# A change to a kernel

A Trainium2 kernel in raw Bass. Each change is traced through the code before it is run; then its result is given, and at the end why.

## The inputs

From the reference program:

~~~python
D_MODEL = 1024
BATCH = 1
SEQ = 256
DEPTH = 2
ROPE_THETA = 500000.0
NORM_EPS = 1e-6
LN_EPS = 1e-5
Q_BLOCK = 128
N_EVEN = (DEPTH + 1) // 2
N_ODD = DEPTH // 2
A_WIDTH = D_MODEL // 2
A_QK_DIM = 64
A_HEADS = A_WIDTH // (2 * A_QK_DIM)
A_V_DIM = 2 * A_QK_DIM
A_ROT = A_QK_DIM // 4
B_WIDTH = D_MODEL // 2
B_GROUPS = 4
B_GROUP_CH = B_WIDTH // B_GROUPS
B_CHUNK = 128
EVEN_IN = 3 * A_WIDTH + 2 * B_WIDTH
C_WIDTH = D_MODEL // 2
C_WINDOWS = (2, 4, 8, 16)
C_GROUPS = len(C_WINDOWS)
C_GROUP_CH = C_WIDTH // C_GROUPS
D_HEADS = 8
D_NOPE = 64
D_ROPE = 32
D_V = 64
D_Q_RANK = 384
D_KV_RANK = 256
D_WIDTH = D_HEADS * D_V
ODD_IN = C_WIDTH + D_Q_RANK + D_KV_RANK + D_ROPE
FFN_DENSE = 2816
N_EXPERTS = 8
TOP_K = 2
FFN_EXPERT = 3584
kernel_name = "hybrid_diffattn_sgu_pool_mla_moe"
~~~

The reference program's inputs, by name, type and shape:

~~~text
x: float32 [1, 256, 1024]
norm_mix_even: float32 [1, 1024]
w_in_even: float32 [1, 1024, 2560]
lam_q1: float32 [1, 64]
lam_k1: float32 [1, 64]
lam_q2: float32 [1, 64]
lam_k2: float32 [1, 64]
subln_g: float32 [1, 128]
sgu_ln_g: float32 [1, 512]
sgu_ln_b: float32 [1, 512]
sgu_w: float32 [1, 4, 128, 128]
sgu_b: float32 [1, 4, 128]
w_out_even: float32 [1, 1024, 1024]
norm_ffn_even: float32 [1, 1024]
ffn_wg: float32 [1, 1024, 2816]
ffn_wu: float32 [1, 1024, 2816]
ffn_wd: float32 [1, 2816, 1024]
norm_mix_odd: float32 [1, 1024]
w_in_odd: float32 [1, 1024, 1184]
pool_w: float32 [1, 4, 128, 128]
pool_scale: float32 [1, 512]
q_norm_g: float32 [1, 384]
w_uq: float32 [1, 384, 768]
kv_norm_g: float32 [1, 256]
w_ukv: float32 [1, 256, 1024]
w_out_odd: float32 [1, 1024, 1024]
norm_ffn_odd: float32 [1, 1024]
router: float32 [1, 1024, 8]
moe_wg: float32 [1, 8, 1024, 3584]
moe_wu: float32 [1, 8, 1024, 3584]
moe_wd: float32 [1, 8, 3584, 1024]
final_norm: float32 [1024]
~~~

## The kernel

This version passes the check below. Parts that the changes do not touch are left out, as marked.

~~~python
import math
from contextlib import ExitStack
import numpy as np
import concourse.bass as bass
from concourse import mybir
F32 = mybir.dt.float32
F32R = mybir.dt.float32r
I32 = mybir.dt.int32
ALU = mybir.AluOpType
ACT = mybir.ActivationFunctionType
AX = mybir.AxisListType
P = 128
D = 1024
S = 256
T = S // P
# ... lines 16 to 25 left out
NE, FE = 8, 3584
FB = FE // 512
SLOTS = P
EXTRA = 2 * S // (SLOTS + 1)
ITEMS = NE + EXTRA
# ... lines 31 to 70 left out
def trunk(nc, A, consts_d, bands_d, out):
    units, groups = [], {}
    def add(name, src, shape, quantum):
# ... lines 74 to 76 left out
    def add_out(name, w):
        rows = w[512 * (name == "oe"):512 * (name == "oe") + 512, :].rearrange("(c p) n -> p c n", p=P)
# ... lines 79 to 90 left out
    def add_down(f):
        w = widths[f]
        rows = A["ffn_wd"][0][512 * f:512 * f + w, :].rearrange("(c p) n -> p c n", p=P)
# ... lines 94 to 116 left out
    Q1 = units[-1].first + units[-1].quanta
    quanta = [(u, k) for u, unit in enumerate(units) for k in range(unit.quanta)]
    RING1, RING2, NQ = 4, 7, 4
    ORDER = []
    for f in range(FB):
        ORDER += [("gate", f), ("up", f)]
        if f:
            ORDER.append(("down", f - 1))
# ... lines 125 to 132 stand in the diff
    for name, k in (("mix_even", 4), ("sgu_w", 1), ("qk_a", 8), ("mixed", 2), ("p0_a", 1), ("ob", 2),
                    ("p1_a", 2), ("oa", 2), ("ffn", 4), ("rrow", 1), ("mix_odd", 4), ("cq", 2), ("ckv", 1), ("qk_d", 8),
                    ("pooled", 4), ("p0_d", 2), ("poolout", 4), ("p1_d", 4), ("od", 2), ("router", 4), ("prefix", 1)):
        fills[name] = n
# ... lines 137 to 147 left out
    with ExitStack() as ctx:
        def sbuf(name, shape, dt=F32, on=ctx):
            return on.enter_context(nc.sbuf_tensor(name, [P] + list(shape), dt))
        def sem(name):
            return ctx.enter_context(nc.semaphore(name))
# ... lines 153 to 159 left out
        gate_of = sbuf("gate_of", [T, ITEMS])
        active = ctx.enter_context(nc.sbuf_tensor("active", [1, ITEMS + 1], I32))
        expert = ctx.enter_context(nc.sbuf_tensor("expert", [1, ITEMS], I32))
        xn = sbuf("xn", [T, D])
# ... lines 164 to 167 left out
        tokens = sbuf("tokens", [T, D])
        xg_rows = sbuf("xg_rows", [D])
        y_hi = sbuf("y_hi", [D], F32R)
        gain = sbuf("gain", [D])
        gcol = sbuf("gcol", [40])
        rw = sbuf("rw", [KC, NE])
# ... lines 174 to 180 stand in the diff
        kT = sbuf("kT", [MAPS, S], on=even)
        e = sbuf("e", [MAPS, S], on=even)
        eT = sbuf("eT", [T, MAPS, P], on=even)
# ... lines 184 to 220 left out
        gate = sbuf("gate", [T, NE], on=route)
        gtmp = sbuf("gtmp", [T, NE], on=route)
        place = sbuf("place", [T, NE], on=route)
        over = sbuf("over", [4, NE], on=route)
        wts = sbuf("wts", [T, 4], on=route)
        rows = sbuf("rows", [T, ITEMS], on=route)
        valid = sbuf("valid", [T, ITEMS], on=route)
# ... lines 228 to 230 left out
        hT_hi = sbuf("hT_hi", [2, 4, P], F32R)
        hT_lo = sbuf("hT_lo", [2, 4, P], F32R)
        y_lo = sbuf("y_lo", [D], F32R)
        pick = sbuf("pick", [T, SLOTS])
        pickT = sbuf("pickT", [S], F32R)
# ... lines 236 to 241 stand in the diff
        pooledT = qf[:, :, :, :].rearrange("p t m d -> p (t m d)")[:, 0:4 * S].rearrange("p (g s) -> p g s", g=4)
        qf_junk = qf[:, :, :, :].rearrange("p t m d -> p t (m d)")
        ps = ctx.enter_context(nc.psum_tensor("ps", [P, 8, 512], F32))
        flat = ps[:, :, :].rearrange("p b n -> p (b n)")
        xs = nc.dram_tensor("xs", (ITEMS + 1, P, D), F32, kind="Internal").ap()
        def st(name, k=0, n=None):
            at, w = dict(SSQ=(0, 8), MS=(8, 8), ROOT=(16, 8), NEGMAX=(24, 8), ESUM=(32, 8), MAX=(40, 8), EINV=(48, 8),
                         SUM=(56, 2), NEGMU=(58, 2), VSQ=(60, 2), LDOT=(62, 2), LEXP=(64, 2), NLAM=(66, 1), TMP=(67, 1),
                         JUNK=(68, 1), MARK=(69, 1), LEFT=(70, 1), NEGMAX1=(72, 8), ESUM1=(80, 8),
                         EINV1=(88, 8), RSTD=(96, 2), LNBIAS=(98, 2), RSTDQK=(100, 4),
                         SUBC=(104, 1), TABLE=(105, 1))[name]
            return stats[:, at + k:at + k + (w if n is None else n)]
# ... lines 254 to 256 left out
        ident = con("ident")
        def slot(s):
            return ring_a[:, s] if s < RING1 else ring_b[:, s - RING1]
        ident_in, const_in, x_in, lead_gain_in, grow_in, gain_in, even_in, bands_in, odd_in, rw_in = map(sem, (
            "ident_in", "const_in", "x_in", "lead_gain_in", "grow_in", "gain_in", "even_in", "bands_in", "odd_in", "rw_in"))
        loaded = [sem(f"loaded{s}") for s in range(RING2)]
        first_in = [sem(f"first_in{k}") for k in range(units[0].quanta - 1)]
        hi_done, lo_done, q_used = sem("hi_done"), sem("lo_done"), sem("q_used")
        t_ready = [sem("t_ready0"), sem("t_ready1")]
        t_free = [sem("t_free0"), sem("t_free1")]
        t_head, evacuated, kv_first = map(sem, ("t_head", "evacuated", "kv_first"))
        lead_gain_turned, lead_gain_done, gains_turned, gains_done = map(sem, (
            "lead_gain_turned", "lead_gain_done", "gains_turned", "gains_done"))
        ssq_done, ms_done, root_done, rstd_done = map(sem, ("ssq_done", "ms_done", "root_done", "rstd_done"))
        dve_chain = sem("dve_chain")
        lam_dot, lam_exp, roped = sem("lam_dot"), sem("lam_exp"), sem("roped")
        mu_done, vsq_done, ln_ready, ln_step, ln_applied = map(sem, (
            "mu_done", "vsq_done", "ln_ready", "ln_step", "ln_applied"))
        sgu_masked, ob_done, oa_done, od_done = map(sem, ("sgu_masked", "ob_done", "oa_done", "od_done"))
        scored, sc_read, negmax, exped, combined, o_ready = map(sem, (
            "scored", "sc_read", "negmax", "exped", "combined", "o_ready"))
        diag_done, row_done, fgate = sem("diag_done"), sem("row_done"), sem("fgate")
        fsilu, fmul, f_head, f_done, down_added = map(sem, ("fsilu", "fmul", "f_head", "f_done", "down_added"))
        kpe_done = sem("kpe_done")
        h_done = sem("h_done")
        logits_done, top_done, top_exp, sel_done, routed = map(sem, (
            "logits_done", "top_done", "top_exp", "sel_done", "routed"))
        rwg_done = sem("rwg_done")
# ... lines 285 to 296 stand in the diff
        def emptied(k):
            return t_free[k % 2], k // 2 + 1
        def fbank(k):
# ... lines 300 to 302 left out
        def _(sp):
            sp.dma_start(table[:, 0:P], consts_d[:, 0:P]).then_inc(ident_in, 16)
            for t in range(T):
                sp.dma_start(h[:, t, :], A["x"][0].rearrange("(t p) d -> p t d", p=P)[:, t]).then_inc(x_in, 16)
# ... lines 307 to 312 left out
            sp.dma_start(table[:, P:CONSTS], consts_d[:, P:CONSTS]).then_inc(const_in, 16)
            for u, unit in enumerate(units):
                if u == 0:
                    continue
                if u >= RING1:
                    before = units[u - RING1]
                    sp.wait_ge(lo_done, before.first + before.quanta)
                sp.dma_start(slot(u % RING1)[:, 0:unit.size].rearrange("p (c n) -> p c n", c=unit.shape[0]),
                             unit.src).then_inc(loaded[u % RING1], 16)
# ... lines 322 to 326 left out
            def load(j, i, ex, wait=True):
                kind, f = ORDER[j]
                if wait:
                    sp.wait_ge(lo_done, Q1 + QI * i + 4 * (j - RING2 + 1))
                c = 4 if kind == "down" else KC
                sp.dma_start(slot(j % RING2).rearrange("p (c n) -> p c n", c=c), source(kind, f, ex)).then_inc(
                    loaded[j % RING2], 16)
            for j in range(RING2):
                if j < RING1:
                    last = units[U1 - RING1 + j]
                    sp.wait_ge(lo_done, last.first + last.quanta)
                elif j == RING1:
                    sp.wait_ge(h_done, 4)
                load(j, 0, 0, wait=False)
            def load_tokens(n):
# ... lines 342 to 365 stand in the diff
            sp.wait_ge(stored, 16 * T)
        @block.gpsimd
        def _(pool):
# ... lines 369 to 386 left out
            for t in range(T):
                vg = proj[:, t, 2048:2560]
                pool.tensor_scalar(vg, vg, st("ROOT", t, 1), st("LNBIAS", t, 1), ALU.mult, ALU.add).then_inc(ln_step, 1)
# ... lines 390 to 392 left out
                pool.tensor_tensor(vg, vg, gain[:, 512:1024], ALU.add).then_inc(ln_applied, 1)
# ... lines 394 to 402 left out
            pool.dma_start(xs.rearrange("n p d -> p n d"), zeros[:, :].rearrange("p (u d) -> p u d", u=1).to_broadcast(
                [P, ITEMS + 1, D])).then_inc(xs_cleared, 16)
# ... lines 405 to 407 left out
            pool.wait_ge(rows_done, 1)
            for t in range(T):
                for n in range(2):
# ... lines 411 to 416 stand in the diff
            heads_made = [0]
            copy = nc.scalar.activation
            for name in GCOLS:
# ... lines 420 to 423 left out
            def hi_upto(n):
                while split[0] < min(n, Q1):
# ... lines 426 to 432 left out
                    if q >= NQ:
                        act.wait_ge(q_used, q - NQ + 1)
                    copy(w_hi[:, q % NQ, 0:w], slot(u % RING1)[:, k * w:(k + 1) * w], ACT.Copy).then_inc(hi_done, 1)
                    split[0] += 1
            def norm_sums(srcs, junk):
                for c, src in enumerate(srcs):
                    copy(junk[c], src, ACT.Square, accum_out=st("SSQ", c, 1)).then_inc(ssq_done, 1)
            def half_sums(half, tiles=range(T)):
                for t in tiles:
                    cols = slice(512 * half, 512 * half + 512)
                    copy(xn[:, t, cols], h[:, t, cols], ACT.Square,
                         accum_out=st("SSQ", 2 * half + t, 1)).then_inc(ssq_done, 1)
            def root(n, w, at=0):
                act.wait_ge(ms_done, n)
                copy(st("ROOT", at, w), st("MS", at, w), ACT.Sqrt).then_inc(root_done, 1)
# ... lines 448 to 464 left out
            def evac(k, dst, src):
                act.wait_ge(*filled(k))
                copy(dst, src, ACT.Copy).then_inc(t_free[k % 2], 1)
# ... lines 468 to 640 left out
            act.wait_ge(q_used, end("pool"))
# ... lines 642 to 649 left out
            for f in range(4):
# ... lines 651 to 654 left out
                copy(xt_hi[:, f, :], ps[:, 6 + k % 2, 0:256], ACT.Copy, scale=pool_s[:, f:f + 1]).then_inc(t_head, 1)
# ... lines 656 to 679 left out
            copy(wts[:, :, 1:2], wts[:, :, 0:1], ACT.Exp).then_inc(top_exp, 1)
            assert split[0] == Q1
            def expert_head(i, q):
                j, k = q // 4, q % 4
                if k == 0:
                    fills_before = U1 // RING1 if j % RING2 < RING1 else 0
                    act.wait_ge(loaded[j % RING2], 16 * (fills_before + UI // RING2 * i + j // RING2 + 1))
                act.wait_ge(q_used, Q1 + QI * i + q - NQ + 1)
                nc.scalar.activation(w_hi[:, (Q1 + q) % NQ, 0:1024], slot(j % RING2)[:, 1024 * k:1024 * k + 1024],
                                     ACT.Copy).then_inc(hi_done, 1)
            def gathered_heads(n):
# ... lines 691 to 746 stand in the diff
            chain = [0]
            split = [0]
            v = nc.vector
            def link(ins):
                chain[0] += 1
                ins.then_inc(dve_chain, 1)
                dve.wait_ge(dve_chain, chain[0])
            def lo_upto(n):
                while split[0] < min(n, Q1):
# ... lines 756 to 759 left out
                    v.tensor_tensor(w_lo[:, q % NQ, 0:w], slot(u % RING1)[:, k * w:(k + 1) * w],
                                    w_hi[:, q % NQ, 0:w].bitcast(F32), ALU.subtract).then_inc(lo_done, 1)
                    split[0] += 1
            ssq = [0]
            roots = [0]
            heads_seen = [0]
            def mean_eps(w, width, eps=NORM_EPS, src="SSQ"):
                v.tensor_scalar(st("MS", 0, w), st(src, 0, w), 1.0 / width, eps, ALU.mult, ALU.add).then_inc(ms_done, 1)
# ... lines 768 to 771 left out
            def rstd(halves=True):
                ssq[0] += 4 if halves else 2
                dve.wait_ge(ssq_done, ssq[0])
                if halves:
                    link(v.tensor_tensor(st("SSQ", 0, 2), st("SSQ", 0, 2), st("SSQ", 2, 2), ALU.add))
# ... lines 777 to 1084 left out
            v.tensor_tensor(rwg[:, :, :], rw[:, :, :], gcol[:, GCOLS["norm_ffn_odd"]:GCOLS["norm_ffn_odd"] + KC].rearrange(
                "p (c u) -> p c u", u=1).to_broadcast([P, KC, NE]), ALU.mult).then_inc(rwg_done, 1)
# ... lines 1087 to 1095 left out
            for half in range(2):
                cols = slice(512 * half, 512 * half + 512)
# ... lines 1098 to 1118 left out
            link(v.tensor_tensor(flat1, flat1, flat2, ALU.add))
            link(v.reduce_sum(rank[:, :, :], cmp1[:, :, :, :], AX.X))
            v.tensor_scalar(sel[:, :, :], rank[:, :, :], 2.0, None, ALU.is_lt).then_inc(sel_done, 1)
            for half in range(2):
                cols = slice(512 * half, 512 * half + 512)
# ... lines 1124 to 1131 stand in the diff
            dve.wait_ge(*filled(k))
            v.tensor_copy(over[:, 2, :], ps[:, 6 + k % 2, 16:24])
            link(v.tensor_scalar(place[:, :, :], ps[:, 6 + k % 2, 0:T * NE].rearrange("p (t n) -> p t n", t=T), 1.0, None,
                                 ALU.add))
            link(v.tensor_tensor(place[:, :, :], place[:, :, :], sel[:, :, :], ALU.mult))
            link(v.tensor_scalar(slot_of[:, :, 0:NE], place[:, :, :], -1.0, None, ALU.add))
# ... lines 1138 to 1148 left out
            def extras():
# ... lines 1150 to 1153 left out
                v.tensor_scalar(place[:, :, :], slot_of[:, :, 0:NE], -float(SLOTS), None, ALU.add)
                one = cmp2[:, 0, 0:EXTRA, :]
                nth = con("iota8")[:, 0:EXTRA].rearrange("p (x u) -> p x u", u=1).to_broadcast([P, EXTRA, NE])
                link(v.tensor_tensor(one, over[:, 1, :].rearrange("p (u b) -> p u b", u=1).to_broadcast([P, EXTRA, NE]),
                                     nth, ALU.is_equal))
                link(v.tensor_tensor(one, one, o_row.to_broadcast([P, EXTRA, NE]), ALU.mult))
# ... lines 1160 to 1167 stand in the diff
                        row = src[:, t, :].rearrange("p (u b) -> p u b", u=1).to_broadcast([P, EXTRA, NE])
                        ins = v.tensor_tensor(cmp1[:, t, 0:EXTRA, :], row, one, ALU.mult)
                    link(ins)
                    link(v.reduce_sum(dst[:, :, NE:ITEMS], cmp1[:, :, 0:EXTRA, :], AX.X))
                v.memset(st("JUNK"), 0.0).then_inc(routed, 1)
                dve.wait_ge(routed, 1)
            def token_rows():
                slots = slot_of[:, :, 0:ITEMS]
                v.tensor_scalar(valid[:, :, :], slots, 0.0, None, ALU.is_ge)
                link(v.tensor_scalar(rows[:, :, :], slots, float(SLOTS), None, ALU.is_lt))
                link(v.tensor_tensor(valid[:, :, :], valid[:, :, :], rows[:, :, :], ALU.mult))
                nth = con("iota")[:, 0:ITEMS].rearrange("p (u n) -> p u n", u=1).to_broadcast([P, T, ITEMS])
                v.scalar_tensor_tensor(out=rows[:, :, :], in0=nth, scalar=float(SLOTS), in1=slots, op0=ALU.mult, op1=ALU.add)
                used = over[:, 3, 0:EXTRA].rearrange("p (u n) -> p u n", u=1).to_broadcast([P, T, EXTRA])
                link(v.tensor_tensor(valid[:, :, NE:ITEMS], valid[:, :, NE:ITEMS], used, ALU.mult))
                link(v.scalar_tensor_tensor(out=rows[:, :, :], in0=rows[:, :, :], scalar=1.0, in1=valid[:, :, :], op0=ALU.add,
                                            op1=ALU.mult))
                for t in range(T):
                    v.reduce_sum(row_f[:, t, 0:1], rows[:, t, :], AX.X)
                    ins = v.reduce_max(row_f[:, t, 1:2], rows[:, t, :], AX.X)
# ... lines 1188 to 1193 stand in the diff
                v.tensor_tensor(w_lo[:, (Q1 + q) % NQ, 0:1024], slot(j % RING2)[:, 1024 * k:1024 * k + 1024],
                                w_hi[:, (Q1 + q) % NQ, 0:1024].bitcast(F32), ALU.subtract).then_inc(lo_done, 1)
            def choose(n):
                for t in range(T):
                    ins = v.tensor_scalar(pick[:, t, :], con("iota"), slot_of[:, t, bass.ds(n, 1)], None, ALU.is_equal)
                ins.then_inc(picked, 1)
            def gathered_rests(n):
# ... lines 1201 to 1206 stand in the diff
            gates()
# ... lines 1208 to 1270 stand in the diff
            for t in range(T):
                v.scalar_tensor_tensor(out=xn[:, t, :], in0=h[:, t, :], scalar=st("ROOT", t, 1),
                                       in1=gain[:, :], op0=ALU.mult, op1=ALU.mult).then_inc(out_ready, 1)
        @block.tensor
        def _(pe):
# ... lines 1276 to 1278 left out
            def three(out_, a_hi, a_lo, q, c0, c1, first, last):
                pe.matmul(out_, a_hi, w_hi[:, q, c0:c1], start=first, stop=False)
                pe.matmul(out_, a_hi, w_lo[:, q, c0:c1], start=False, stop=False)
                return pe.matmul(out_, a_lo, w_hi[:, q, c0:c1], start=False, stop=last)
# ... lines 1283 to 1289 left out
            def keep_pace(n, bank, w):
                for _ in range(n):
                    pe.matmul(ps[:, bank, 0:w], ident, table[:, 0:w], start=True, stop=True)
# ... lines 1293 to 1325 left out
            def mix_rows(q, c, a_hi, a_lo, banks, first):
# ... lines 1327 to 1330 left out
                ins.then_inc(q_used, 1)
# ... lines 1332 to 1483 left out
            def ffn_up(f, name):
                w, part, base = widths[f], int(name == "up"), 4 if f == 1 else 0
                unit = units[groups[name][f]]
# ... lines 1487 to 1516 left out
            def ffn_down(f):
                pe.wait_ge(f_done, f + 1)
                for n, u in enumerate(groups["down"][f:] if f == LAST else groups["down"][f:f + 1]):
                    unit = units[u]
# ... lines 1521 to 1657 left out
            for c in range(4):
                q = first("oo_mix") + c
                pe.wait_ge(lo_done, q + 1)
# ... lines 1661 to 1708 left out
            pe.matmul(o[:, NE:2 * NE], ones, sel[:, 0, :], start=False, stop=True)
            pe.matmul(o[:, 2 * NE:3 * NE], ones, sel[:, 0, :], start=True, stop=False)
            pe.matmul(o[:, 2 * NE:3 * NE], ones, sel[:, 1, :], start=False, stop=True).then_inc(t_ready[k % 2], 1)
# ... lines 1712 to 1720 stand in the diff
                        ins = pe.transpose(o, xg_rows[:, P * c:P * (c + 1)], ident)
                    else:
                        for t in range(T):
# ... lines 1724 to 1732 stand in the diff
                    pe.wait_ge(lo_done, Q1 + QI * i + q + 1)
                    for c in range(2):
                        kc = 2 * kq + c
# ... lines 1736 to 1795 stand in the diff
       "moe_wg", "moe_wu", "moe_wd", "final_norm"]
def kernel(**inputs):
    import numpy as np
# ... lines 1799 to 1809 left out
~~~

## The check

Each version is built for the chip and then run in the instruction-level simulator with its race detector on. The run must end, and the outputs must be finite and agree with the reference within bounds. A version can fail by a data race, a semaphore race, a deadlock, NaN or inf, wrong values, a read of memory that it has not written, or a refusal by the build. The simulator fills memory that was never written with NaN and refuses most reads of bytes that still belong to an earlier tile. The race detector takes semaphore waits and drains, with what follows from them, as order. Queue order serves between TensorE's matmuls and transposes, except in the row-tile case below; on another engine it does not order a compute instruction's write after an earlier compute instruction's read, whatever the distance. It also counts as data races, when nothing orders them, two engines on one PSUM bank and 32-partition quadrant, reads included; two matmuls from different row tiles of one tiling mode into one bank and quadrant; and two Pool instructions in which different Q7 cores both read or both write the same 16 partitions, the cores being counted from each operand's start partition. A wait on an engine's compute instruction covers its earlier compute instructions. Most reads of SBUF or PSUM bytes last written under another tensor's name are refused, padding included.

## Change 1, to the kernel above

~~~diff
--- before.py
+++ after.py
@@ -125,8 +125,7 @@
     ORDER.append(("down", FB - 1))
     UI = len(ORDER)
     QI = 4 * UI
-    EARLY = 4
-    AHEAD = NQ + EARLY
+    AHEAD = 2 * NQ
     assert UI % RING2 == 0 and QI % NQ == 0 and U1 % RING1 == 0
     pos_of = {o: n for n, o in enumerate(ORDER)}
     fills, n = {}, 0
@@ -174,7 +173,8 @@
         rwg = sbuf("rwg", [KC, NE])
         row_f = sbuf("row_f", [T, 2])
         row_of = ctx.enter_context(nc.sbuf_tensor("row_of", [P, T, 2], I32))
-        sbuf("pad_small", [70])
+        gate_kept = sbuf("gate_kept", [T, 2])
+        sbuf("pad_small", [66])
         even = ExitStack()
         proj = sbuf("proj", [T, 2560], on=even)
         qT = sbuf("qT", [MAPS, S], on=even)
@@ -236,6 +236,7 @@
         ring_b = sbuf("ring_b", [RING2 - RING1, 4096])
         g_act = xn[:, 0, 0:512]
         g_mul = xn[:, 0, 512:1024]
+        y_kept = xn[:, 1, :]
         e_first = xn[:, 0, :].rearrange("p (m k) -> p m k", m=MAPS)
         kf = xn[:, :, 0:768].rearrange("p t (m d) -> p t m d", m=MAPS)
         bands = eT2[:, :, :, :].rearrange("p t m q -> p (t m q)")[:, 0:4 * 384].rearrange("p (g s) -> p g s", g=4)
@@ -285,12 +286,14 @@
         xn_done = sem("xn_done")
         zeroed, xs_cleared, rows_done, xs_in, xg_loaded = map(sem, (
             "zeroed", "xs_cleared", "rows_done", "xs_in", "xg_loaded"))
+        y_out, y_stored, kept_in, kept_added = map(sem, ("y_out", "y_stored", "kept_in", "kept_added"))
         picked, gathered, pickT_ready, pickT_done, xg_head, xg_rest = map(sem, (
             "picked", "gathered", "pickT_ready", "pickT_done", "xg_head", "xg_rest"))
         silu_done, mul_done, hT_ready, hT_head, hT_rest = map(sem, (
             "silu_done", "mul_done", "hT_ready", "hT_head", "hT_rest"))
-        y_head, y_rest, scattered, added = map(sem, ("y_head", "y_rest", "scattered", "added"))
-        experts_done, out_ready, stored = sem("experts_done"), sem("out_ready"), sem("stored")
+        y_head, y_rest, scattered, added, last_added = map(sem, (
+            "y_head", "y_rest", "scattered", "added", "last_added"))
+        out_ready, stored = sem("out_ready"), sem("stored")
         block = ctx.enter_context(nc.Block())
         def filled(k):
             return t_ready[k % 2], k // 2 + 1
@@ -342,24 +345,32 @@
                 sp.wait_ge(xs_in, 16 * 2 * T)
                 sp.wait_ge(gathered, n)
                 sp.dma_start(xg_rows[:, :], xs[n]).then_inc(xg_loaded, 16)
+            def keep_rows(n):
+                sp.wait_ge(y_out, 2 * n + 3)
+                sp.dma_start(xs[n], y_kept).then_inc(y_stored, 16)
             for j in range(RING2, UI):
                 load(j, 0, 0)
                 if j == 10:
                     load_tokens(1)
-            with sp.Fori(1, NE) as i:
+            with sp.Fori(1, NE - 1) as i:
                 for j in range(UI):
                     load(j, i, i)
-                    if j == 10:
+                    if j == 8:
+                        keep_rows(i - 1)
+                    elif j == 10:
                         load_tokens(i + 1)
+            for j in range(UI):
+                load(j, NE - 1, NE - 1)
+                if j == 8:
+                    keep_rows(NE - 2)
             sp.wait_ge(routed, 1)
+            extra_count = sp.value_load(active[0:1, 0:1], min_val=0, max_val=EXTRA)
             with sp.Fori(NE, ITEMS) as i:
-                on = sp.value_load(active[0:1, bass.ds(i, 1)], min_val=0, max_val=1)
-                with sp.If(on > 0):
+                with sp.If(extra_count + NE - i > 0):
                     ex = sp.value_load(expert[0:1, bass.ds(i, 1)], min_val=0, max_val=NE - 1)
+                    load_tokens(i)
                     for j in range(UI):
                         load(j, i, ex)
-                        if j == 10:
-                            load_tokens(i + 1)
             for t in range(T):
                 sp.wait_ge(out_ready, t + 1)
                 sp.dma_start(out[0].rearrange("(t p) d -> p t d", p=P)[:, t], xn[:, t, :]).then_inc(stored, 16)
@@ -411,6 +422,15 @@
                     pool.indirect_dma_start(xs.rearrange("n p d -> (n p) d"),
                                             bass.IndirectOffsetOnAxis(row_of[:, t, n:n + 1], 0), tokens[:, t, :],
                                             None).then_inc(xs_in, 16)
+            pool.wait_ge(xs_in, 16 * 2 * T)
+            pool.wait_ge(gathered, 1)
+            pool.wait_ge(y_stored, 16 * (NE - 1) + 1)
+            for n in range(2):
+                if n:
+                    pool.wait_ge(kept_added, T)
+                for t in range(T):
+                    pool.indirect_dma_start(tokens[:, t, :], None, xs.rearrange("n p d -> (n p) d"),
+                                            bass.IndirectOffsetOnAxis(row_of[:, t, n:n + 1], 0)).then_inc(kept_in, 16)
         @block.scalar
         def _(act):
             split = [0]
@@ -691,56 +711,76 @@
                 act.wait_ge(gathered, n + 1)
                 nc.scalar.activation(xg_hi[:, :, :], ps[:, 0:2, :].rearrange("p b (c s) -> p (b c) s", s=P),
                                      ACT.Copy).then_inc(xg_head, 1)
+            def y_rows(i, half):
+                if half == 0:
+                    act.wait_ge(y_stored, 16 * i + 1)
+                    act.wait_ge(q_used, Q1 + QI * (i + 1))
+                nc.scalar.activation(y_kept[:, 512 * half:512 * half + 512], ps[:, 4 + half, :],
+                                     ACT.Copy).then_inc(y_out, 1)
+            def y_heads(i):
+                act.wait_ge(q_used, Q1 + QI * (i + 1))
+                for half in range(2):
+                    nc.scalar.activation(y_hi[:, 512 * half:512 * half + 512], ps[:, 4 + half, :],
+                                         ACT.Copy).then_inc(y_head, 1)
+            def item_heads(i, start, by_product):
+                done = [start]
+                def heads_upto(n):
+                    while done[0] < n:
+                        expert_head(i, done[0])
+                        done[0] += 1
+                def heads_ahead(unit):
+                    heads_upto(min(4 * (pos_of[unit] + 1) + NQ - 1, QI))
+                def hT_heads(f):
+                    act.wait_ge(hT_ready, FB * i + f + 1)
+                    nc.scalar.activation(hT_hi[:, f % 2], ps[:, 7, :].rearrange("p (c s) -> p c s", c=4),
+                                         ACT.Copy).then_inc(hT_head, 1)
+                for f in range(FB):
+                    if f:
+                        heads_ahead(("gate", f))
+                        hT_heads(f - 1)
+                    heads_ahead(("up", f))
+                    act.wait_ge(q_used, Q1 + QI * i + 4 * (pos_of[("up", f)] + 1))
+                    if f:
+                        act.wait_ge(mul_done, FB * i + f)
+                    nc.scalar.activation(g_act, ps[:, 2 * (f % 2), :], ACT.Silu).then_inc(silu_done, 1)
+                    if by_product and f == 2:
+                        act.wait_ge(pickT_ready, i - NE + 2)
+                        nc.scalar.activation(pickT[:, :], ps[:, 6, 0:S], ACT.Copy).then_inc(pickT_done, 1)
+                heads_ahead(("down", FB - 2))
+                hT_heads(FB - 1)
+                if not by_product:
+                    gathered_heads(i + 1)
+                heads_upto(QI)
+                if not by_product:
+                    heads_upto(QI + NQ)
+                    y_rows(i, 0)
+                    heads_upto(QI + NQ + 1)
+                    y_rows(i, 1)
+                    heads_upto(QI + AHEAD)
             for q in range(NQ - 1):
                 expert_head(0, q)
             gathered_heads(0)
+            copy(st("MARK"), ident[:, 0:1], ACT.Copy).then_inc(y_out, 1)
+            copy(st("LEFT"), ident[:, 0:1], ACT.Copy).then_inc(y_stored, 1)
             for q in range(NQ - 1, AHEAD):
                 expert_head(0, q)
+            with act.Fori(0, NE - 1) as i:
+                item_heads(i, AHEAD, False)
+            item_heads(NE - 1, AHEAD, True)
             act.wait_ge(routed, 1)
-            with act.Fori(0, ITEMS) as i:
-                on = act.value_load(active[0:1, bass.ds(i, 1)], min_val=0, max_val=1)
-                with act.If(on > 0):
-                    done = [AHEAD]
-                    def heads_upto(n):
-                        while done[0] < min(n, QI):
-                            expert_head(i, done[0])
-                            done[0] += 1
-                    def heads_ahead(unit):
-                        heads_upto(4 * (pos_of[unit] + 1) + NQ - 1)
-                    def hT_heads(f):
-                        act.wait_ge(hT_ready, FB * i + f + 1)
-                        nc.scalar.activation(hT_hi[:, f % 2], ps[:, 7, :].rearrange("p (c s) -> p c s", c=4),
-                                             ACT.Copy).then_inc(hT_head, 1)
-                    heads_upto(NQ + EARLY)
-                    act.wait_ge(q_used, Q1 + QI * i + EARLY + 1)
-                    act.wait_ge(pickT_ready, i + 1)
-                    nc.scalar.activation(pickT[:, :], ps[:, 6, 0:S], ACT.Copy).then_inc(pickT_done, 1)
-                    for f in range(FB):
-                        if f:
-                            heads_ahead(("gate", f))
-                            hT_heads(f - 1)
-                        heads_ahead(("up", f))
-                        act.wait_ge(q_used, Q1 + QI * i + 4 * (pos_of[("up", f)] + 1))
-                        if f:
-                            act.wait_ge(mul_done, FB * i + f)
-                        nc.scalar.activation(g_act, ps[:, 2 * (f % 2), :], ACT.Silu).then_inc(silu_done, 1)
-                    heads_ahead(("down", FB - 2))
-                    hT_heads(FB - 1)
-                    gathered_heads(i + 1)
-                    heads_upto(QI)
-                    following = act.value_load(active[0:1, bass.ds(i + 1, 1)], min_val=0, max_val=1)
-                    with act.If(following > 0):
-                        for q in range(NQ - 1):
-                            expert_head(i, QI + q)
-                    act.wait_ge(q_used, Q1 + QI * (i + 1))
-                    for half in range(2):
-                        nc.scalar.activation(y_hi[:, 512 * half:512 * half + 512], ps[:, 4 + half, :],
-                                             ACT.Copy).then_inc(y_head, 1)
-                    with act.If(following > 0):
-                        for q in range(NQ - 1, AHEAD):
-                            expert_head(i, QI + q)
-            act.wait_ge(experts_done, 1)
-            norm_sums([h[:, t, :] for t in range(T)], [xn[:, t, :] for t in range(T)])
+            extra_count = act.value_load(active[0:1, 0:1], min_val=0, max_val=EXTRA)
+            with act.Fori(NE, ITEMS) as i:
+                with act.If(extra_count + NE - i > 0):
+                    y_heads(i - 1)
+                    gathered_heads(i)
+                    item_heads(i, 0, True)
+            copy(st("TABLE"), ident[:, 0:1], ACT.Sqrt)
+            y_heads(extra_count + NE - 1)
+            act.wait_ge(y_stored, 16 * (NE - 1) + 1)
+            for half in range(2):
+                for t in range(T):
+                    act.wait_ge(last_added, T * half + t + 1)
+                    half_sums(half, (t,))
             root(9, 2)
         @block.vector
         def _(dve):
@@ -1124,8 +1164,6 @@
                 ins = v.scalar_tensor_tensor(out=tokens[:, 1, cols], in0=h[:, 1, cols], scalar=st("RSTD", 1, 1),
                                              in1=gain[:, cols], op0=ALU.mult, op1=ALU.mult)
             ins.then_inc(xn_done, 1)
-            v.memset(active[0:1, 0:NE], 1)
-            v.memset(active[0:1, ITEMS:ITEMS + 1], 0)
             v.memset(slot_of[:, :, ITEMS:ITEMS + 1], -1.0)
             link(v.memset(expert[0:1, 0:NE], 0))
             k = fills["prefix"]
@@ -1160,8 +1198,9 @@
                 v.reduce_sum(over[:, 3, 0:EXTRA], one, AX.X)
                 which = con("iota8").rearrange("p (u b) -> p u b", u=1).to_broadcast([P, EXTRA, NE])
                 link(v.tensor_tensor(cmp2[:, 1, 0:EXTRA, :], one, which, ALU.mult))
-                v.tensor_copy(active[0:1, NE:ITEMS], over[0:1, 3, 0:EXTRA])
+                v.reduce_sum(over[0:1, 0, 0:1], over[0:1, 3, 0:EXTRA], AX.X)
                 link(v.reduce_sum(over[:, 2, 0:EXTRA], cmp2[:, 1, 0:EXTRA, :], AX.X))
+                v.tensor_copy(active[0:1, 0:1], over[0:1, 0, 0:1])
                 v.tensor_copy(expert[0:1, NE:ITEMS], over[0:1, 2, 0:EXTRA])
                 for src, dst in ((place, slot_of), (gate, gate_of)):
                     for t in range(T):
@@ -1188,6 +1227,13 @@
                 link(ins)
                 link(v.tensor_tensor(row_f[:, :, 0:1], row_f[:, :, 0:1], row_f[:, :, 1:2], ALU.subtract))
                 v.tensor_scalar(row_of[:, :, :], row_f[:, :, :], -1.0, None, ALU.add).then_inc(rows_done, 1)
+            def kept_gates():
+                kept = NE - 1
+                for n in range(2):
+                    link(v.tensor_tensor(valid[:, :, 0:kept], rows[:, :, 0:kept], row_f[:, :, n:n + 1].to_broadcast(
+                        [P, T, kept]), ALU.is_equal))
+                    link(v.tensor_tensor(valid[:, :, 0:kept], valid[:, :, 0:kept], gate_of[:, :, 0:kept], ALU.mult))
+                    link(v.reduce_sum(gate_kept[:, :, n:n + 1], valid[:, :, 0:kept], AX.X))
             def expert_rest(i, q):
                 j, k = q // 4, q % 4
                 dve.wait_ge(hi_done, Q1 + QI * i + q + 1)
@@ -1201,6 +1247,58 @@
                 dve.wait_ge(xg_head, n + 1)
                 v.tensor_tensor(xg_lo[:, :, :], ps[:, 0:2, :].rearrange("p b (c s) -> p (b c) s", s=P),
                                 xg_hi[:, :, :].bitcast(F32), ALU.subtract).then_inc(xg_rest, 1)
+            def kept_rows(n, t):
+                dve.wait_ge(kept_in, 16 * T * (n + 1))
+                if n:
+                    dve.wait_ge(kept_added, T)
+                v.scalar_tensor_tensor(out=h[:, t, :], in0=tokens[:, t, :], scalar=gate_kept[:, t, n:n + 1], in1=h[:, t, :],
+                                       op0=ALU.mult, op1=ALU.add).then_inc(kept_added, 1)
+            def y_rests(n):
+                for half in range(2):
+                    dve.wait_ge(y_head, 2 * n + half + 1)
+                    v.tensor_tensor(y_lo[:, 512 * half:512 * half + 512], ps[:, 4 + half, :],
+                                    y_hi[:, 512 * half:512 * half + 512].bitcast(F32),
+                                    ALU.subtract).then_inc(y_rest, 1)
+            def add_rows(i, n, signal):
+                for half in range(2):
+                    cols = slice(512 * half, 512 * half + 512)
+                    dve.wait_ge(scattered, 2 * n + half + 1)
+                    for t in range(T):
+                        v.scalar_tensor_tensor(out=h[:, t, cols], in0=ps[:, 2 * (t + 1) + half, :],
+                                               scalar=gate_of[:, t, bass.ds(i, 1)], in1=h[:, t, cols],
+                                               op0=ALU.mult, op1=ALU.add).then_inc(signal, 1)
+            def item_rests(i, start, by_product, kept=False):
+                done = [start]
+                def rests_upto(n):
+                    while done[0] < n:
+                        expert_rest(i, done[0])
+                        done[0] += 1
+                def rests_ahead(unit):
+                    rests_upto(min(4 * (pos_of[unit] + 1) + NQ - 1, QI))
+                def hT_rests(f):
+                    dve.wait_ge(hT_head, FB * i + f + 1)
+                    v.tensor_tensor(hT_lo[:, f % 2], ps[:, 7, :].rearrange("p (c s) -> p c s", c=4),
+                                    hT_hi[:, f % 2].bitcast(F32), ALU.subtract).then_inc(hT_rest, 1)
+                for f in range(FB):
+                    if f:
+                        rests_ahead(("gate", f))
+                        hT_rests(f - 1)
+                    rests_ahead(("up", f))
+                    dve.wait_ge(silu_done, FB * i + f + 1)
+                    if f:
+                        dve.wait_ge(hT_ready, FB * i + f)
+                    v.tensor_tensor(g_mul, g_act, ps[:, 2 * (f % 2) + 1, :], ALU.mult).then_inc(mul_done, 1)
+                    if by_product and f == 0:
+                        choose(i)
+                    if kept and f >= 3:
+                        kept_rows((f - 3) // 2, (f - 3) % 2)
+                rests_ahead(("down", FB - 2))
+                hT_rests(FB - 1)
+                if not by_product:
+                    gathered_rests(i + 1)
+                    rests_upto(QI + AHEAD)
+                else:
+                    rests_upto(QI)
             choose(0)
             for q in range(NQ - 1):
                 expert_rest(0, q)
@@ -1208,63 +1306,25 @@
             gathered_rests(0)
             expert_rest(0, NQ - 1)
             extras()
+            token_rows()
             for q in range(NQ, AHEAD):
                 expert_rest(0, q)
-            token_rows()
-            v.memset(st("LEFT"), 0.0).then_inc(added, 1)
-            with dve.Fori(0, ITEMS) as i:
-                on = dve.value_load(active[0:1, bass.ds(i, 1)], min_val=0, max_val=1)
-                with dve.If(on > 0):
-                    done = [AHEAD]
-                    def rests_upto(n):
-                        while done[0] < min(n, QI):
-                            expert_rest(i, done[0])
-                            done[0] += 1
-                    def rests_ahead(unit):
-                        rests_upto(4 * (pos_of[unit] + 1) + NQ - 1)
-                    def hT_rests(f):
-                        dve.wait_ge(hT_head, FB * i + f + 1)
-                        v.tensor_tensor(hT_lo[:, f % 2], ps[:, 7, :].rearrange("p (c s) -> p c s", c=4),
-                                        hT_hi[:, f % 2].bitcast(F32), ALU.subtract).then_inc(hT_rest, 1)
-                    for f in range(FB):
-                        if f:
-                            rests_ahead(("gate", f))
-                            hT_rests(f - 1)
-                        rests_ahead(("up", f))
-                        dve.wait_ge(silu_done, FB * i + f + 1)
-                        if f:
-                            dve.wait_ge(hT_ready, FB * i + f)
-                        v.tensor_tensor(g_mul, g_act, ps[:, 2 * (f % 2) + 1, :], ALU.mult).then_inc(mul_done, 1)
-                        if f == 1:
-                            dve.wait_ge(pickT_ready, i + 1)
-                            choose(i + 1)
-                    rests_ahead(("down", FB - 2))
-                    hT_rests(FB - 1)
-                    gathered_rests(i + 1)
-                    rests_upto(QI)
-                    following = dve.value_load(active[0:1, bass.ds(i + 1, 1)], min_val=0, max_val=1)
-                    with dve.If(following > 0):
-                        for q in range(NQ - 1):
-                            expert_rest(i, QI + q)
-                    for half in range(2):
-                        dve.wait_ge(y_head, 2 * i + half + 1)
-                        v.tensor_tensor(y_lo[:, 512 * half:512 * half + 512], ps[:, 4 + half, :],
-                                        y_hi[:, 512 * half:512 * half + 512].bitcast(F32),
-                                        ALU.subtract).then_inc(y_rest, 1)
-                    with dve.If(following > 0):
-                        for q in range(NQ - 1, AHEAD):
-                            expert_rest(i, QI + q)
-                    dve.wait_ge(scattered, i + 1)
-                    dve.wait_ge(added, 2 * i + 1)
-                    for t in range(T):
-                        v.scalar_tensor_tensor(out=h[:, t, :], in0=flat[:, 1024 * (t + 1):1024 * (t + 2)],
-                                               scalar=gate_of[:, t, bass.ds(i, 1)], in1=h[:, t, :],
-                                               op0=ALU.mult, op1=ALU.add).then_inc(added, 1)
-                    dve.wait_ge(added, 2 * i + 3)
-                    v.memset(st("MARK"), 0.0)
-            v.memset(st("JUNK"), 0.0).then_inc(experts_done, 1)
-            ssq[0] += 2
+            kept_gates()
+            with dve.Fori(0, NE - 1) as i:
+                item_rests(i, AHEAD, False)
+            item_rests(NE - 1, AHEAD, True, kept=True)
+            extra_count = dve.value_load(active[0:1, 0:1], min_val=0, max_val=EXTRA)
+            with dve.Fori(NE, ITEMS) as i:
+                with dve.If(extra_count + NE - i > 0):
+                    y_rests(i - NE)
+                    add_rows(i - 1, i - NE, added)
+                    gathered_rests(i)
+                    item_rests(i, 0, True)
+            y_rests(extra_count)
+            add_rows(extra_count + NE - 1, extra_count, last_added)
+            ssq[0] += 4
             dve.wait_ge(ssq_done, ssq[0])
+            link(v.tensor_tensor(st("SSQ", 0, 2), st("SSQ", 0, 2), st("SSQ", 2, 2), ALU.add))
             mean_eps(2, D)
             link(inverse(2))
             dve.wait_ge(gain_in, 16 * 4)
@@ -1712,9 +1772,10 @@
             keep_pace(5, 5, 256)
             pe.wait_ge(xn_done, 2)
             def gather(n, moved):
-                pe.wait_ge(picked, n + 1)
                 if moved:
                     pe.wait_ge(xg_loaded, 16 * n)
+                else:
+                    pe.wait_ge(picked, 1)
                 for c in range(KC):
                     o = ps[:, c // 4, P * (c % 4):P * (c % 4 + 1)]
                     if moved:
@@ -1724,9 +1785,6 @@
                             ins = pe.matmul(o, tokens[:, t, P * c:P * (c + 1)], pick[:, t, :], start=(t == 0),
                                             stop=(t == T - 1))
                 ins.then_inc(gathered, 1)
-                for t in range(T):
-                    ins = pe.transpose(ps[:, 6, P * t:P * (t + 1)], pick[:, t, :], ident)
-                ins.then_inc(pickT_ready, 1)
             def gate_up(i, part, quanta_of, first, f):
                 for kq in quanta_of:
                     q = 4 * first + kq
@@ -1736,60 +1794,70 @@
                         ins = three(ps[:, 2 * (f % 2) + part, :], xg_hi[:, kc, :], xg_lo[:, kc, :], (Q1 + q) % NQ,
                                     512 * c, 512 * c + 512, kc == 0, kc == KC - 1)
                     ins.then_inc(q_used, 1)
-            gather(0, False)
-            keep_pace(4, 5, 256)
-            pe.wait_ge(xg_head, 1)
-            pe.wait_ge(xg_rest, 1)
-            gate_up(0, 0, range(EARLY), 0, 0)
-            pe.wait_ge(routed, 1)
-            with pe.Fori(0, ITEMS) as i:
-                on = pe.value_load(active[0:1, bass.ds(i, 1)], min_val=0, max_val=1)
-                with pe.If(on > 0):
-                    def hidden(f):
-                        pe.wait_ge(mul_done, FB * i + f + 1)
-                        if f:
-                            pe.wait_ge(hT_rest, FB * i + f)
-                        for c in range(4):
-                            ins = pe.transpose(ps[:, 7, P * c:P * (c + 1)], g_mul[:, P * c:P * (c + 1)], ident)
-                        ins.then_inc(hT_ready, 1)
-                    def down(f, chunks=range(4)):
-                        pe.wait_ge(hT_rest, FB * i + f + 1)
-                        for c in chunks:
-                            q = 4 * pos_of[("down", f)] + c
-                            pe.wait_ge(lo_done, Q1 + QI * i + q + 1)
-                            for half in range(2):
-                                ins = three(ps[:, 4 + half, :], hT_hi[:, f % 2, c, :], hT_lo[:, f % 2, c, :], (Q1 + q) % NQ,
-                                            512 * half, 512 * half + 512, f == 0 and c == 0, f == FB - 1 and c == 3)
-                            ins.then_inc(q_used, 1)
-                    for f in range(FB):
-                        if f == 1:
-                            pe.wait_ge(added, 2 * i + 1)
-                        if f >= 2:
-                            pe.wait_ge(mul_done, FB * i + f - 1)
-                        gate_up(i, 0, range(0 if f else EARLY, 4), pos_of[("gate", f)], f)
-                        if f:
-                            hidden(f - 1)
-                        gate_up(i, 1, range(4), pos_of[("up", f)], f)
-                        if f:
-                            down(f - 1, range(4 if f < FB - 1 else 3))
-                    hidden(FB - 1)
-                    down(FB - 2, range(3, 4))
-                    pe.wait_ge(pickT_done, i + 1)
+            def item(i, by_product):
+                def hidden(f):
+                    pe.wait_ge(mul_done, FB * i + f + 1)
+                    if f:
+                        pe.wait_ge(hT_rest, FB * i + f)
+                    for c in range(4):
+                        ins = pe.transpose(ps[:, 7, P * c:P * (c + 1)], g_mul[:, P * c:P * (c + 1)], ident)
+                    ins.then_inc(hT_ready, 1)
+                def down(f, chunks=range(4)):
+                    pe.wait_ge(hT_rest, FB * i + f + 1)
+                    for c in chunks:
+                        q = 4 * pos_of[("down", f)] + c
+                        pe.wait_ge(lo_done, Q1 + QI * i + q + 1)
+                        for half in range(2):
+                            ins = three(ps[:, 4 + half, :], hT_hi[:, f % 2, c, :], hT_lo[:, f % 2, c, :], (Q1 + q) % NQ,
+                                        512 * half, 512 * half + 512, f == 0 and c == 0, f == FB - 1 and c == 3)
+                        ins.then_inc(q_used, 1)
+                pe.wait_ge(xg_head, i + 1)
+                pe.wait_ge(xg_rest, i + 1)
+                for f in range(FB):
+                    if f >= 2:
+                        pe.wait_ge(mul_done, FB * i + f - 1)
+                    gate_up(i, 0, range(4), pos_of[("gate", f)], f)
+                    if f:
+                        hidden(f - 1)
+                    gate_up(i, 1, range(4), pos_of[("up", f)], f)
+                    if f == 1 and not by_product:
+                        pe.wait_ge(y_out, 2 * i + 1)
+                    elif f == 1:
+                        pe.wait_ge(y_out, 2 * NE - 1)
+                    if f:
+                        down(f - 1, range(4 if f < FB - 1 else 3))
+                    if f == 2 and by_product:
+                        pe.wait_ge(picked, i - NE + 3)
+                        for t in range(T):
+                            ins = pe.transpose(ps[:, 6, P * t:P * (t + 1)], pick[:, t, :], ident)
+                        ins.then_inc(pickT_ready, 1)
+                hidden(FB - 1)
+                down(FB - 2, range(3, 4))
+                if not by_product:
                     gather(i + 1, True)
-                    down(FB - 1)
-                    pe.wait_ge(xg_head, i + 2)
-                    pe.wait_ge(xg_rest, i + 2)
-                    following = pe.value_load(active[0:1, bass.ds(i + 1, 1)], min_val=0, max_val=1)
-                    with pe.If(following > 0):
-                        gate_up(i, 0, range(EARLY), UI, 0)
+                down(FB - 1)
+                if by_product:
+                    pe.wait_ge(pickT_done, i - NE + 2)
                     for half in range(2):
-                        pe.wait_ge(y_rest, 2 * i + half + 1)
+                        pe.wait_ge(y_rest, 2 * (i - NE + 1) + half + 1)
                         for t in range(T):
                             o = ps[:, 2 * (t + 1) + half, :]
                             pe.matmul(o, pickT[:, P * t:P * (t + 1)], y_hi[:, 512 * half:512 * half + 512], start=True, stop=False)
                             ins = pe.matmul(o, pickT[:, P * t:P * (t + 1)], y_lo[:, 512 * half:512 * half + 512], start=False,
                                             stop=True)
-                    ins.then_inc(scattered, 1)
+                        ins.then_inc(scattered, 1)
+            gather(0, False)
+            keep_pace(4, 5, 256)
+            with pe.Fori(0, NE - 1) as i:
+                item(i, False)
+            item(NE - 1, True)
+            pe.wait_ge(routed, 1)
+            extra_count = pe.value_load(active[0:1, 0:1], min_val=0, max_val=EXTRA)
+            with pe.Fori(NE, ITEMS) as i:
+                with pe.If(extra_count + NE - i > 0):
+                    gather(i, True)
+                    pe.wait_ge(added, 4 * (i - NE + 1))
+                    item(i, True)
 INS = ["x", "norm_mix_even", "w_in_even", "lam_q1", "lam_k1", "lam_q2", "lam_k2", "subln_g", "sgu_ln_g", "sgu_ln_b",
        "sgu_w", "sgu_b", "w_out_even", "norm_ffn_even", "ffn_wg", "ffn_wu", "ffn_wd", "norm_mix_odd", "w_in_odd",
        "pool_w", "pool_scale", "q_norm_g", "w_uq", "kv_norm_g", "w_ukv", "w_out_odd", "norm_ffn_odd", "router",
~~~

### Trace

1. Hunks in order.
- Constants: `AHEAD` becomes 2 * NQ = 8, the same value as before.
- SBUF: `gate_kept` [T, 2] takes 4 floats from the pad, 70 to 66. `y_kept` is xn[:, 1, :].
- Semaphores: y_out, y_stored, kept_in, kept_added and last_added come in; experts_done goes.
- SP: stores `y_kept` to xs[n] for items 0..6. Extras run under `extra_count + NE - i > 0`.
- Pool: gathers xs rows back into `tokens`.
- ACT, DVE, PE: the item loop is split into items 0..6 in a loop, item 7 static and extras 8..10. Only items from 7 on use the scatter through pick, pickT, y_hi and y_lo.
- extras(): the count goes to active[0:1, 0:1].
- `kept_gates`, `kept_rows` and a halved final norm are new.

2. Constants for the hand runs: FB = 7, UI = 21, QI = 84, NQ = 4, NE = 8, EXTRA = 512 // 129 = 3, ITEMS = 11. From the ORDER loop: gate0 0, up0 1, gate1 2, up1 3, down0 4, gate2 5, up2 6, down1 7, gate3 8, up3 9, down2 10. Unit p covers quanta 4p..4p+3.

3. Does `y_kept` get overwritten while its store reads it? The `LEFT` copy brings y_stored to 1. y_rows(0) waits for 1, y_rows(1) for 17, y_rows(6) for 97. Store n waits y_out >= 2n+3: the `MARK` copy gives 1 and items 0..n give 2(n+1). Each level requires the full 16 of every previous store, so the +1 and the 16s do not stand in for one another. Closed by `act.wait_ge(y_stored, 16 * i + 1)`.

4. Can down(0) of item i overwrite banks 4 and 5 before y is copied? PE waits y_out 2i+1 at f == 1: 1 for item 0, 3 for item 1, 15 (`2 * NE - 1`) for item 7. These are the counts after item i-1's two copies. Closed.

5. Does SP block itself at `keep_rows(i - 1)`, j == 8? It needs y_rows(i-1, 1). That follows head QI+4, which waits for one used quantum of item i. PE needs slot 0's load, the early splits and the tokens of `load_tokens(i)` for that quantum, all issued before j == 8. SP proceeds.

6. xs and `tokens`. load_tokens(n) counts 1, then 2..7, then 8 and up, so xg_loaded 16n fits. keep_rows(n) writes xs[n] after PE consumed its load, since y of item n follows gather(n). For n = 0 SP already passed the xs_in wait in load_tokens(1). The pool's read-back waits xs_in 64, gathered 1 and y_stored 113, and its second pair waits kept_added 2. `kept_rows` waits 32 then 64. Rows belonging to item 7 or extras return token data, but `kept_gates` compares only columns 0:7, so their gate is 0.

7. DVE read-after-write. In extras(), the row sum of over[0:1, 3] follows the link after the reduction that writes over[:, 3], and the copy to active follows another link. kept_rows of n = 1 waits kept_added 2. add_rows comes after `scattered`, which follows y_rest, issued on DVE after kept_rows, so h is ordered too. The route buffers `rows` and `valid` are read in `kept_gates` before DVE's first mul_done, and hT_hi cannot be written until PE has seen that. Nothing found here.

8. Extras counters. y_head, y_rest and scattered start from item 7 as number 0: PE waits y_rest 2*(7-8+1)+1 = 1 and then 2, add_rows(7, 0) waits scattered 1 and 2, and `added` reaches 4 for the extra at i = 8. These agree.

9. The pick transposes moved from `gather` into item, and pickT's copy into `item_heads`. Item 7, ACT, at f == 2:
- `heads_ahead(("gate", 2))`, `hT_heads(1)`, then `heads_ahead(("up", 2))`;
- the last calls heads_upto(min(4 * (6 + 1) + 4 - 1, 84)) = heads_upto(31), so heads go up to quantum 30;
- silu waits q_used for 28 quanta of this item, which PE reaches after up2;
- then `act.wait_ge(pickT_ready, i - NE + 2)`, value 1, stands before any further head.

10. Item 7, PE, at f == 2: gate2 (20..23), hidden(1), up2 (24..27), then `down(f - 1, range(4 if f < FB - 1 else 3))` = down(1, range(4)), and only after it
`if f == 2 and by_product:` with the transposes and `ins.then_inc(pickT_ready, 1)`.
down(1) uses unit 7, quanta 28..31. For c = 3, q = 31, it waits `pe.wait_ge(lo_done, Q1 + QI * i + q + 1)`, that is 32 splits of this item.

11. Can quantum 31 be split by then? lo_done for 31 needs DVE's `expert_rest(7, 31)`, which waits hi_done for it, which needs ACT's `expert_head(7, 31)`. At f == 2 ACT has gone to 30. Head 31 comes in `heads_ahead(("gate", 3))` at f == 3, after the pickT wait. That wait needs the transposes, which PE queues behind the matmuls of q = 31. ACT waits for PE, PE for DVE's lo 31, DVE for ACT's hi 31.

12. Could something else release it?
- pickT_ready has no other increment: the one in `gather` was removed, and items 0..6 run with by_product False.
- The ring is not the obstacle: head 31 needs q_used of 28, already met, but the instruction has not been reached in ACT's program.
- Starting with AHEAD = 8 heads done does not matter, since 31 > 8 and the loop only fills to 31.
- The Trainium skill's TensorE page allows only weight loads to be pulled ahead and keeps matmuls in program order, so the transposes cannot pass the blocked down(1).
- DVE's own limit is the same: rests_upto(31) at up2, and at f == 3 it stops in expert_rest(7, 31). `choose(7)` at f == 0 gives picked 2, so that wait is not part of the cycle.

13. The removed version had no such cycle: transposes followed `gather` immediately, and ACT's copy came before the f loop.

14. Weighing. Items 0..6 have no pick step and run through; no race, unwritten read or illegal operand came out of steps 3 to 8. The cycle in item 7 depends on no input and no timing, since item 7 is always executed and the three program orders are fixed. The forecast is that every run stops in item 7 with ACT on pickT_ready, PE on lo_done and DVE on hi_done.

Verdict before the run: it deadlocks (chance of passing: 3 in 100).

### Result

The version deadlocked.

~~~text
DeadlockException: Deadlock detected!
simulate(): machine quiescent with 35 timeline(s) still parked — deadlock:
  core 0 I-1728: parked on SemWait { wait: SyncWait { sync_type: semaphore, id: 185, ant_name: Some("pickT_ready"), wait_mode: sem_ge_imm, wait_value: Some(1), wait_reg: None }, receive_overhead_ns: 8 }
  core 0 I-3542: parked on SemWait { wait: SyncWait { sync_type: semaphore, id: 120, ant_name: Some("hi_done"), wait_mode: sem_ge_imm, wait_value: Some(739), wait_reg: None }, receive_overhead_ns: 7 }
[cut]
~~~

## Trying a fix

Step 11 found it. Parked `pickT_ready` value 1 is ACT's wait in item 7; `hi_done` 739 is likely DVE's for quantum 31, 588 + 32 plus `Q1` = 119, whose lines are left out. The message is cut before PE's wait. PE's transposes must precede `down(1)`.

~~~diff
--- before.py
+++ after.py
@@ -1825,6 +1825,4 @@
                     elif f == 1:
                         pe.wait_ge(y_out, 2 * NE - 1)
-                    if f:
-                        down(f - 1, range(4 if f < FB - 1 else 3))
                     if f == 2 and by_product:
                         pe.wait_ge(picked, i - NE + 3)
@@ -1832,4 +1830,6 @@
                             ins = pe.transpose(ps[:, 6, P * t:P * (t + 1)], pick[:, t, :], ident)
                         ins.then_inc(pickT_ready, 1)
+                    if f:
+                        down(f - 1, range(4 if f < FB - 1 else 3))
                 hidden(FB - 1)
                 down(FB - 2, range(3, 4))
~~~

After up2 PE needs only `picked`, which `choose(i)` raised at f == 0, so `pickT_ready` rises, ACT copies and reaches head 31, and `down(1)` proceeds. Bank 6 has no other user among the items, and `pickT_done` orders the next transposes; no count changes. The remaining risk is a second fault in what the deadlock hid: the kept rows from f == 3 on, the extras and the final norm. Their counts agree on paper, so a pass is likely. Chance of passing: 82 in 100.

The patched version passed the check.

The run confirms that the circle is gone and that nothing it reached afterwards fails the check; no printed line tells whether an extra item ran, and the patched version was not run on a chip. The patch cures the fault and keeps the whole change; only `down(1)` now follows the transposes. "PE's transposes must precede `down(1)`" is too strong: ACT's pickT wait could instead stand after head 31. `Q1` = 119 was a guess at left-out lines.

## Why change 1 failed

The rule comes from the code: a wait may not precede, on its own engine, an instruction on which its increment depends. Before the change, the transposes followed `gather` and ACT's copy stood before the f loop, so the transposes waited for no quantum whose head ACT makes after its pickT wait.

A chip would hang too: the waits are real semaphores, and the matmuls stay in program order. Not run on a chip.

The trace in hindsight. Steps 9 to 11 decided it, and they hold. The positions (up2 at 6, down1 at 7), `heads_upto(31)`, the y_rows waits 1, 17 and 97, y_stored 113, xs_in 64 and picked 2 all agree with the code when recounted.

Step 7's "hT_hi cannot be written until PE has seen that" concerns a sharing of space between the route buffers and hT_hi that the printed lines do not lay out; the ordering stated still holds. The patched version passed with only the transposes moved, so the check found none of the hazards examined in steps 3 to 8. The trace named no second fault, and the run showed none.

To carry over. When a wait or its increment moves within a software-pipelined loop, count how far the waiting engine has run ahead at the wait, and compare with the last quantum the signalling engine must consume before it reaches the increment.
